# A change to a kernel

A Trainium2 kernel in raw Bass. Each change is traced through the code before it is run; then its result is given, and at the end why.

## The inputs

From the reference program:

~~~python
D_MODEL = 2048
BATCH = 1
SEQ = 256
DEPTH = 2
N_MIXERS = 2
N_ATTN_LAYERS = (DEPTH + 1) // 2
N_CONV_LAYERS = DEPTH // 2
HEAD_DIM = 128
N_HEADS = D_MODEL // HEAD_DIM
N_KV_HEADS = 4
N_REP = N_HEADS // N_KV_HEADS
IDX_HEADS = 16
IDX_DIM = 64
TOPK_MAX = 256
Q_BLOCK = 128
CONV_WIDTH = 3
FFN_HIDDEN = int(math.ceil(8 * D_MODEL / 3 / 256) * 256)
ROPE_THETA = 10000.0
RMS_EPS = 1e-6
Q_COLS = N_HEADS * HEAD_DIM
KV_COLS = N_KV_HEADS * HEAD_DIM
QI_COLS = IDX_HEADS * IDX_DIM
ATTN_IN_COLS = Q_COLS + 2 * KV_COLS + QI_COLS + IDX_DIM + IDX_HEADS
ATTN_SPLITS = (Q_COLS, Q_COLS + KV_COLS, Q_COLS + 2 * KV_COLS,
               Q_COLS + 2 * KV_COLS + QI_COLS, Q_COLS + 2 * KV_COLS + QI_COLS + IDX_DIM)
kernel_name = "hybrid_dsa_shortconv_swiglu"
_drawn_inputs = setup_inputs
def setup_inputs(seed: int = 0) -> dict:
    key = jax.random.key(seed)
    ks = jax.random.split(key, 16)
    f32 = jnp.float32
    def w(k, shape, fan_in):
        return jax.random.normal(k, shape, f32) * (fan_in ** -0.5)
    def gain(k, shape):
        return 1.0 + 0.02 * jax.random.normal(k, shape, f32)
    na, nc = N_ATTN_LAYERS, N_CONV_LAYERS
    return {
        "x": jax.random.normal(ks[0], (BATCH, SEQ, D_MODEL), f32),
        "attn_norm": gain(ks[1], (na, D_MODEL)),
        "attn_w_in": w(ks[2], (na, D_MODEL, ATTN_IN_COLS), D_MODEL),
        "attn_q_norm": gain(ks[3], (na, HEAD_DIM)),
        "attn_k_norm": gain(ks[4], (na, HEAD_DIM)),
        "attn_w_out": w(ks[5], (na, N_HEADS * HEAD_DIM, D_MODEL), N_HEADS * HEAD_DIM),
        "conv_norm": gain(ks[6], (nc, D_MODEL)),
        "conv_w_in": w(ks[7], (nc, D_MODEL, 3 * D_MODEL), D_MODEL),
        "conv_w": w(ks[8], (nc, CONV_WIDTH, D_MODEL), CONV_WIDTH),
        "conv_w_out": w(ks[9], (nc, D_MODEL, D_MODEL), D_MODEL),
        "ffn_norm": gain(ks[10], (DEPTH, D_MODEL)),
        "ffn_w_gate": w(ks[11], (DEPTH, D_MODEL, FFN_HIDDEN), D_MODEL),
        "ffn_w_up": w(ks[12], (DEPTH, D_MODEL, FFN_HIDDEN), D_MODEL),
        "ffn_w_down": w(ks[13], (DEPTH, FFN_HIDDEN, D_MODEL), FFN_HIDDEN),
    }
def setup_inputs(seed=0):
    import zlib
    import numpy as np
    out = dict(_drawn_inputs(seed))
    spreads = {}
    factors = {'attn_q_norm': 8.0, 'attn_k_norm': 8.0, 'conv_norm': 2.828, 'ffn_norm': 3.277}
    for name, (base, spread) in spreads.items():
        noise = np.random.default_rng([zlib.crc32(name.encode()), seed]).standard_normal(out[name].shape)
        drawn = base * np.exp(spread * noise) if base else spread * noise
        out[name] = jnp.asarray(drawn.astype(out[name].dtype))
    for name, factor in factors.items():
        out[name] = (out[name] * factor).astype(out[name].dtype)
    return out
~~~

## The kernel

This version passes the check below. Parts that the changes do not touch are left out, as marked.

~~~python
from contextlib import ExitStack
import numpy as np
import concourse.bass as bass
from concourse import mybir
from concourse.alu_op_type import AluOpType as ALU
ACT = mybir.ActivationFunctionType
F32 = mybir.dt.float32
F32R = mybir.dt.float32r
AX_X = mybir.AxisListType.X
P = 128
TOK = 256
D = 2048
# ... lines 13 to 16 left out
FT = F // P
TOPK = 64
EPS = 1e-6
RING = 4
SLOT = 1024
WIDE, NARROW = 512, 256
# ... lines 23 to 29 left out
S_AO = S_QKV + KV * 12
S_GU0 = S_AO + 4 * 8
S_DN0 = S_GU0 + (FT // 4) * 16
S_CV = S_DN0 + 4 * 22
S_CO = S_CV + 4 * 24
S_GU1 = S_CO + 4 * 8
S_DN1 = S_GU1 + (FT // 4) * 16
S_END = S_DN1 + 4 * 22
BLOCKS = FT // 4
def trunk(nc, x, attn_w_in, attn_w_out, conv_w_in, conv_w_out, w_gate, w_up, w_down,
          gains, head_gains, conv_taps, tables, mats, bounds, out):
    with ExitStack() as ctx:
        def sb(name, shape, dt=F32, stack=ctx):
            return stack.enter_context(nc.sbuf_tensor(name, shape, dt))
        def sem(name):
            return ctx.enter_context(nc.semaphore(name))
        stage = sb("stage", [P, RING, SLOT])
        w_hi = sb("w_hi", [P, RING, SLOT], F32R)
        w_lo = sb("w_lo", [P, RING, SLOT], F32R)
# ... lines 49 to 61 left out
        t_raw = sb("t_raw", [P, 3, WIDE], stack=raw_part)
        raw_part.close()
        sb("gated_colsum_rstd", [P, 3, WIDE])
# ... lines 65 to 70 left out
        t_hi = sb("t_hi", [P, 3, WIDE], F32R, stack=in_ffn)
        t_lo = sb("t_lo", [P, 3, WIDE], F32R, stack=in_ffn)
# ... lines 73 to 139 left out
        loaded = [sem(f"loaded{i}") for i in range(RING)]
        v_loaded = [sem(f"v_loaded{i}") for i in range(RING)]
# ... lines 142 to 147 left out
        xs_ready = sem("xs_ready")
# ... lines 149 to 153 left out
        t_step = sem("t_step")
        t_first = sem("t_first")
        t_high = sem("t_high")
        t_ready = sem("t_ready")
        t_used = sem("t_used")
        p1_taken = sem("p1_taken")
        evicted = sem("evicted")
        res_squared = sem("res_squared")
# ... lines 162 to 223 left out
        hid_made = sem("hid_made")
# ... lines 225 to 263 left out
        MIXED_PAIRS = (3, 6)
        MIXED_K = tuple(2 * kp for kp in MIXED_PAIRS)
# ... lines 266 to 271 left out
        def _(sp):
            def load(n, pos, rows_of, width):
                k = rows_of.shape[0] // P
                if not isinstance(n, int) or n >= RING:
                    sp.wait_ge(lo_done, n - (RING - 1))
                dst = stage[:, pos, 0:k * width].rearrange("p (k n) -> p k n", k=k)
                sp.dma_start(dst, rows_of.rearrange("(k p) n -> p k n", p=P)).then_inc(loaded[pos], 16)
            def load_block(n, w, base, col, width, tiles):
                per = SLOT // width if width >= NARROW else 4
                for s in range(tiles // per):
                    load(n + s, s % RING, w[s * per * P:(s + 1) * per * P, base:][:, bass.ds(col, width)], width)
            def load_x(j):
                sp.dma_start(res[:, :, WIDE * j:WIDE * (j + 1)],
                             x[:, WIDE * j:WIDE * (j + 1)].rearrange("(a p) n -> p a n", p=P)).then_inc(in_x[j], 16)
# ... lines 286 to 289 left out
            for c in range(4):
                rows_of = w_in[c * WIDE:(c + 1) * WIDE, D + 2 * KV * HD:]
                load(S_KI + 2 * c, 2 * c % RING, rows_of[:, IH * ID:IH * ID + ID + IH], ID + IH)
                load(S_KI + 2 * c + 1, (2 * c + 1) % RING, rows_of[:, 0:NARROW], NARROW)
                if c < 2:
                    load_x(c + 2)
            with sp.Fori(1, 4) as i:
                load_block(S_QI + 4 * i, w_in, D + 2 * KV * HD, NARROW * i, NARROW, KT)
            with sp.Fori(0, KV) as g:
                n = S_QKV + 12 * g
                for s in range(4):
                    rows4 = slice(s * 4 * P, (s + 1) * 4 * P)
                    sp.wait_ge(lo_done, n + s - (RING - 1))
                    dst = stage[:, s, :].rearrange("p (k n) -> p k n", k=4)
                    for side, arrived in ((0, loaded[s]), (1, v_loaded[s])):
                        src = w_in[rows4, D + side * KV * HD:][:, bass.ds(HD * g, HD)]
                        sp.dma_start(dst[:, :, side * HD:(side + 1) * HD],
                                     src.rearrange("(k p) n -> p k n", p=P)).then_inc(arrived, 16)
                load_block(n + 4, w_in, 0, WIDE * g, NARROW, KT)
                load_block(n + 8, w_in, NARROW, WIDE * g, NARROW, KT)
            def load_wide(first, w, tiles):
                slots = tiles // 2
                with sp.Fori(0, 2) as i:
                    for u in range(2):
                        for s in range(slots):
                            load(first + 2 * slots * i + u * slots + s, (u * slots + s) % RING,
                                 w[s * 2 * P:(s + 1) * 2 * P, WIDE * u:][:, bass.ds(2 * WIDE * i, WIDE)], WIDE)
            def load_ffn(first, layer):
                with sp.Fori(0, BLOCKS) as i:
                    for s in range(KT // 2):
                        rows2 = slice(2 * s * P, 2 * (s + 1) * P)
                        for side, w in enumerate((w_gate[layer], w_up[layer])):
                            j = 2 * s + side
                            load(first + 16 * i + j, j % RING, w[rows2, :][:, bass.ds(WIDE * i, WIDE)], WIDE)
            load_wide(S_AO, attn_w_out, KT)
            load_ffn(S_GU0, 0)
            load_wide(S_DN0, w_down[0], FT)
            for i in range(4):
                for u, base in enumerate((D, 2 * D, 0)):
                    load_block(S_CV + 24 * i + 8 * u, conv_w_in, base, WIDE * i, WIDE, KT)
            load_wide(S_CO, conv_w_out, KT)
            load_ffn(S_GU1, 1)
            load_wide(S_DN1, w_down[1], FT)
            for j in range(3):
                cols = slice(WIDE * j, WIDE * (j + 1))
                sp.wait_ge(out_ready, j + 1)
                sp.dma_start(out[:, cols].rearrange("(a p) n -> p a n", p=P), res[:, :, cols]).then_inc(stored, 16)
            for a in range(2):
                sp.wait_ge(out_ready, 4 + a)
                sp.dma_start(out[a * P:(a + 1) * P, 3 * WIDE:], res[:, a, 3 * WIDE:]).then_inc(stored, 16)
            sp.wait_ge(stored, 80)
        @block.tensor
        def _(pe):
            def stream(n, banks, width, tiles, moving, ready=None, count=P, place=0, after=None,
                       only=None, every=1):
                per = SLOT // width if width >= NARROW else 4
                step = width if width >= NARROW else count
                for s in only or range(tiles // per):
                    pe.wait_ge(lo_done, n + every * s + 1)
                    for kk in range(per):
                        k = s * per + kk
                        if ready is not None:
# ... lines 352 to 354 left out
                        slot = (place + every * s) % RING
                        last = k == tiles - 1
                        def high(m):
                            at = slice(kk * step + m * P, kk * step + m * P + count)
                            return pe.matmul(ps[0:count, banks[m], :], w_hi[:, slot, at], rhs,
                                             start=k == 0, stop=last)
                        def low(m):
                            at = slice(kk * step + m * P, kk * step + m * P + count)
                            return pe.matmul(ps[0:count, banks[m], TOK:], w_lo[:, slot, at], rhs[:, 0:TOK],
# ... lines 364 to 370 left out
            def stream_rows(n, banks, tiles, operand, ready=None, place=0, after=None, first_half=None):
                for s in range(tiles // 2):
                    pe.wait_ge(lo_done, n + s + 1)
                    slot = (place + s) % RING
                    for kk in range(2):
                        k = 2 * s + kk
                        if ready is not None:
                            ready(k)
                        cols = slice(kk * WIDE, (kk + 1) * WIDE)
                        for a in range(2):
# ... lines 381 to 386 left out
                            if first_half is not None and k == tiles - 1 and a == 0:
# ... lines 388 to 393 left out
            def xs_wait(stage_no):
                def ready(k):
                    if k % 4 == 0:
                        pe.wait_ge(xs_ready, 4 * stage_no + k // 4 + 1)
# ... lines 398 to 410 left out
            def turn_x(j):
                pe.wait_ge(in_x[j], 16)
                if j >= 2:
                    pe.wait_ge(xs_ready, j - 1)
                turn_rows(res[:, :, WIDE * j:WIDE * (j + 1)], X_BANKS[j % 2]).then_inc(res_turned, 1)
            def turn_res(q, j):
                pe.wait_ge(res_added, 4 * (q - 1) + j + 1)
                if j and q == 2:
                    pe.wait_ge(xs_ready, 4 * q + j)
                elif j:
                    pe.wait_ge(x_scaled, 16 * (q // 2) + 4 * j)
                elif q == 1:
                    pe.wait_ge(o_read, 2 * KV)
                elif q == 2:
                    pe.wait_ge(hidden_ready, BLOCKS)
                else:
                    pe.wait_ge(y_ready, 4)
                turn_rows(res[:, :, WIDE * j:WIDE * (j + 1)],
# ... lines 429 to 446 left out
            def score_heads(i):
# ... lines 448 to 451 left out
                for h in range(4):
                    half = slice(ID * (h % 2), ID * (h % 2) + ID)
                    for a, (c0, c1) in enumerate(COLS):
# ... lines 455 to 459 left out
            for c in range(4):
                stream(S_KI, (4,), ID + IH, KT, xs_tile, xs_wait(0), count=ID + IH, only=(c,), every=2)
# ... lines 462 to 464 left out
            pe.wait_ge(xs_ready, 4)
# ... lines 466 to 498 left out
            def logits(p):
# ... lines 500 to 502 left out
                for a, (c0, c1) in enumerate(COLS):
# ... lines 504 to 507 left out
            def turn_prob(p):
                for a, blocks in enumerate((range(4), range(4, 12))):
# ... lines 510 to 522 left out
            def group(g, p, after_kv, after_q01, after_q23):
                n = S_QKV + 12 * g
                if p is None:
# ... lines 526 to 529 left out
                if p is None:
# ... lines 531 to 534 left out
                if p is None:
# ... lines 536 to 541 left out
            with pe.Fori(1, KV) as g:
# ... lines 543 to 557 left out
            def turn_hidden(blocks):
                pe.wait_ge(hid_made, 2 * blocks + 2)
# ... lines 560 to 567 left out
            def x_mixed(s, form):
                return sx[:, s, form, 0:P], sx[:, s, form, P:TOK]
            def half_slot(slot, kk):
                cols = slice(kk * WIDE, (kk + 1) * WIDE)
                return w_hi[:, slot, cols], w_lo[:, slot, cols]
            def plain_pair(n, kp, bank_free, between=None):
                ends = kp == KT // 2 - 1
                for side, products in enumerate((((P2, lambda k: x_half(k, 0)), (P4, lambda k: x_half(k, 1))),
                                                 ((P3, lambda k: x_half(k, 0)), (P8, lambda k: x_half(k, 1))))):
                    slot = (2 * kp + side) % RING
                    pe.wait_ge(lo_done, n + 2 * kp + side + 1)
                    for bank, x_of in products:
                        if kp == 0:
                            bank_free(bank)
                        for kk in range(2):
                            mm = product(bank, x_of(2 * kp + kk), *half_slot(slot, kk),
                                         kp == 0 and kk == 0, ends and kk == 1)
                    mm.then_inc(slot_used, 1)
                    if side == 0 and between is not None:
                        between()
            def mixed_pair(n, kp, units, bank_free):
                s = MIXED_PAIRS.index(kp)
                first, last = s == 0, s == len(MIXED_PAIRS) - 1
                k1, k2 = 2 * kp, 2 * kp + 1
                g, u = 2 * kp % RING, (2 * kp + 1) % RING
                if first:
                    for bank in (P1, P5, P6, P7):
                        bank_free(bank)
                pe.wait_ge(lo_done, n + 2 * kp + 1)
                product(P1, x_half(k1, 0), *half_slot(g, 0), first, last)
                product(P2, x_half(k2, 0), *half_slot(g, 1), False, False).then_inc(slot_used, 1)
                pe.wait_ge(lo_done, n + 2 * kp + 2)
                product(P3, x_mixed(s, 2), *half_slot(u, 1), False, False)
                product(P5, x_mixed(s, 0), *half_slot(u, 0), first, last).then_inc(slot_used, 1)
                pe.wait_ge(t_ready, 2 * units + s + 1)
                product(P6, x_mixed(s, 1), t_hi[:, 1, :], t_lo[:, 1, :], first, last)
                product(P4, x_half(k2, 1), t_hi[:, 2, :], t_lo[:, 2, :], False, False)
                product(P7, x_mixed(s, 3), t_hi[:, 0, :], t_lo[:, 0, :], first, last).then_inc(t_used, 1)
            def ffn(layer, first, q):
                done = BLOCKS * layer
                def free_at_first(bank):
                    if bank in (P2, P4):
                        pe.wait_ge(res_added, 4 * q - 1)
                    elif bank in (P1, P5):
                        pe.wait_ge(res_added, 4 * q)
                    elif bank in (P6, P7):
                        pe.wait_ge(x_scaled, 16 * layer + 16)
                def body(i, first_time):
                    n = first + 16 * i
                    units = done + i
                    def free_later(bank):
                        if bank == P1:
                            pe.wait_ge(p1_taken, units)
                        else:
                            pe.wait_ge(evicted, EVICTS * (units - 1) + EVICT_NO[bank])
                        if bank in (P6, P7):
                            pe.wait_ge(hidden_ready, units)
                    bank_free = free_at_first if first_time else free_later
                    for kp in range(KT // 2):
                        if first_time and kp % 2 == 0:
                            pe.wait_ge(xs_ready, 4 * q + kp // 2 + 1)
                        if kp in MIXED_PAIRS:
                            mixed_pair(n, kp, units, bank_free)
                        elif kp == 1:
                            plain_pair(n, kp, bank_free,
                                       (lambda: turn_res(q, 3)) if first_time else lambda: turn_hidden(units - 1))
                        else:
                            plain_pair(n, kp, bank_free)
                body(0, True)
                with pe.Fori(1, BLOCKS) as i:
                    body(i, False)
# ... lines 639 to 643 left out
            ffn(0, S_GU0, 1)
            for j in range(4):
                if j == 0:
                    pe.wait_ge(p1_taken, BLOCKS)
                    pe.wait_ge(evicted, EVICTS * (BLOCKS - 1) + EVICT_NO[P5])
                elif j == 1:
                    pe.wait_ge(evicted, EVICTS * (BLOCKS - 1) + EVICT_NO[P4])
                else:
                    pe.wait_ge(res_added, 4 + j - 1)
                stream_rows(S_DN0 + 22 * j, LATE_BANKS[j % 2], FT, hs, None if j else hidden_wait(BLOCKS), 22 * j,
                            {2: [(lambda: turn_res(2, j - 1)) if j else lambda: turn_hidden(BLOCKS - 1)]})
            def turn_z(i):
# ... lines 656 to 658 left out
                else:
                    pe.wait_ge(xs_ready, 12)
# ... lines 661 to 684 left out
            for j in range(4):
                if j == 0:
                    pe.wait_ge(z_made, 8)
                elif j == 1:
# ... lines 689 to 693 left out
            ffn(1, S_GU1, 3)
            for j in range(4):
                if j == 0:
                    pe.wait_ge(p1_taken, 2 * BLOCKS)
                    pe.wait_ge(evicted, EVICTS * (2 * BLOCKS - 1) + EVICT_NO[P5])
                elif j == 1:
                    pe.wait_ge(evicted, EVICTS * (2 * BLOCKS - 1) + EVICT_NO[P4])
                else:
                    pe.wait_ge(out_ready, j - 1)
                stream_rows(S_DN1 + 22 * j, LATE_BANKS[j % 2], FT, hs, None if j else hidden_wait(2 * BLOCKS), 22 * j,
                            None if j else {2: [lambda: turn_hidden(2 * BLOCKS - 1)]},
                            half_made if j == 3 else None)
        @block.scalar
        def _(act):
            def split(first, slots, per_loop=0, i=0, at=0, after_first=None):
                for j in range(at, at + slots):
                    n = first + per_loop * i + j
                    if after_first is not None:
                        act.wait_ge(t_first, after_first)
                    act.wait_ge(loaded[j % RING], 16 * ((first + j) // RING + 1) + 16 * (per_loop // RING) * i)
                    if first + j >= RING:
                        act.wait_ge(slot_used, n - (RING - 1))
                    nc.scalar.activation(w_hi[:, j % RING, :], stage[:, j % RING, :], ACT.Copy).then_inc(hi_done, 1)
            def take_cross(banks, dst, n_done, sem_out, count=P):
                act.wait_ge(slot_used, n_done)
                b0, b1 = banks
                nc.scalar.activation(dst, ps[0:count, b0:b1, TOK:], ACT.Copy).then_inc(sem_out, 1)
# ... lines 721 to 724 left out
            def res_square(q, j):
                act.wait_ge(res_added, 4 * (q - 1) + j + 1)
                act.wait_ge(res_squared, 4 + 8 * (q - 1) + 2 * j)
                for a in range(2):
                    nc.scalar.activation(junk_rows[:, a, :], res[:, a, WIDE * j:WIDE * (j + 1)], ACT.Square,
                                         accum_out=ss[:, q, a, j:j + 1]).then_inc(res_squared, 1)
# ... lines 731 to 736 left out
            def forms_high(q, j):
                done = 4 * (q // 2) + j
                act.wait_ge(res_turned, 4 * q + j + 1)
                act.wait_ge(mixed_step, 4 * (2 * (q // 2) + j // 2))
                act.wait_ge(xs_ready, 4 * q + j)
# ... lines 742 to 745 left out
                act.wait_ge(x_scaled, 4 * done + 4)
# ... lines 747 to 754 left out
            def steps_between(first, slots, steps, per_loop=0, i=0, at=0):
                for j in range(slots):
                    split(first, 1, per_loop, i, at + j)
# ... lines 758 to 761 left out
            for j in range(4):
                res_high(0, j, X_BANKS[j % 2])
                for n in (2 * j, 2 * j + 1):
                    act.wait_ge(loaded[n % RING], 16 * (n // RING + 1))
                    if n >= RING:
                        act.wait_ge(slot_used, n - (RING - 1))
                    w = START_WIDTHS[n % 2]
                    nc.scalar.activation(w_hi[:, n % RING, 0:w], stage[:, n % RING, 0:w], ACT.Copy).then_inc(hi_done, 1)
                if j == 0:
                    for dst, src in ((tab, tables), (mat_a, mats[:, 2:7, :]), (bound, bounds), (hgain, head_gains),
                                     (taps, conv_taps)):
                        act.dma_start(dst.ap(), src).then_inc(in_small, 16)
            for a in range(2):
                for h in range(2):
                    if a or h:
                        act.wait_ge(res_squared, 2 * a + h)
                    nc.scalar.activation(square[:, :, :].rearrange("p m t -> p (m t)"),
                                         res[:, a, 2 * WIDE * h:2 * WIDE * (h + 1)], ACT.Square,
                                         accum_out=ss[:, 0, a, h:h + 1]).then_inc(res_squared, 1)
# ... lines 781 to 794 left out
            def qkv_halves(g, u):
                if u == 0 and isinstance(g, int):
# ... lines 797 to 800 left out
            def gain_k(g):
                act.wait_ge(qkv_scaled, 3 * g + 1)
                if isinstance(g, int):
# ... lines 804 to 809 left out
            def gain_q(g, u):
                act.wait_ge(qkv_scaled, 3 * g + 2 + u)
                if u == 0 and isinstance(g, int):
                    act.wait_ge(qi_ready, 4)
                elif not isinstance(g, int) or g:
# ... lines 815 to 838 left out
            def copy_pt(p):
                for a, (c0, c1) in enumerate(((0, 512), (512, 1536))):
# ... lines 841 to 854 left out
            def group(g, steps):
                for j in range(12):
                    if j < RING:
# ... lines 858 to 866 left out
            with act.Fori(1, KV) as g:
# ... lines 868 to 877 left out
            def take_p1(units, n):
                act.wait_ge(slot_used, n + 2 * MIXED_PAIRS[-1] + 1)
                act.wait_ge(t_ready, 2 * units + 2)
# ... lines 881 to 891 left out
            def mixed_high(count):
                act.wait_ge(t_step, 3 * count + 3)
                nc.scalar.activation(t_hi[:, :, :], t_raw[:, :, :], ACT.Copy).then_inc(t_high, 1)
            def ffn(layer, first, q):
                done = BLOCKS * layer
                def unit_steps(i):
                    n = first + 16 * i
                    return {0: [lambda: take_p1(done + i, n)], 2: [lambda: silu(done + i, q)],
                            6: [lambda: hidden_high(done + i, i)]}
                def unit(i, steps):
                    for j in range(16):
                        s = MIXED_PAIRS.index(j // 2) if j // 2 in MIXED_PAIRS else None
                        count = None if s is None else 2 * (done + i) + s
                        split(first, 1, 16, i, j, None if s is None or j % 2 == 0 else count + 1)
                        if s is not None and j % 2:
                            mixed_high(count)
                        for step in steps.get(j, ()):
                            step()
                unit(0, merged(norm_steps(q, 3), {10: [lambda: act.wait_ge(rs_ready, q)]}))
                with act.Fori(1, BLOCKS) as i:
                    unit(i, unit_steps(i - 1))
                return unit_steps(BLOCKS - 1)
            def project(first, q, tiles, before):
                slots = tiles // 2
                for j in range(4):
                    steps_between(first, slots, norm_steps(q, j - 1) if j else before, at=slots * j)
# ... lines 918 to 949 left out
            before = ffn(0, S_GU0, 1)
# ... lines 951 to 953 left out
            before = ffn(1, S_GU1, 3)
# ... lines 955 to 957 left out
        def _(dve):
            tt = nc.vector.tensor_tensor
            def split(first, slots, per_loop=0, i=0, at=0):
                for j in range(at, at + slots):
                    n = first + per_loop * i + j
                    dve.wait_ge(hi_done, n + 1)
                    p = j % RING
                    tt(w_lo[:, p, :], stage[:, p, :], f32(w_hi[:, p, :]), ALU.subtract).then_inc(lo_done, 1)
            def steps_between(first, slots, steps, per_loop=0, i=0, at=0):
                for j in range(slots):
                    split(first, 1, per_loop, i, at + j)
                    for step in steps.get(j, ()):
                        step()
            def stat_sum_step(no):
                dve.wait_ge(res_squared, 4)
# ... lines 973 to 980 left out
            def res_low(q, j, bank=TURN_BANK):
                for m in range(4):
                    k = 4 * j + m
                    dve.wait_ge(res_hi, 8 * q + 4 * j + 2 * (m // 2) + 2)
                    ins = nc.vector.scalar_tensor_tensor(
                        xs[:, k, TOK:], ps[:, bank + m // 2, TOK * (m % 2):TOK * (m % 2 + 1)], gain[:, q, k:k + 1],
                        f32(xs[:, k, 0:TOK]), ALU.mult, ALU.subtract)
                ins.then_inc(xs_ready, 1)
            def forms_low(q, j):
                dve.wait_ge(x_hi, 4 * (q // 2) + j + 1)
                ins = tt(xs[:, 4 * j:4 * j + 4, TOK:], scaled[:, :, :], f32(xs[:, 4 * j:4 * j + 4, 0:TOK]), ALU.subtract)
                if j % 2 == 0:
                    ins.then_inc(xs_ready, 1)
            def mix_x(q, j):
                if j == 3:
                    dve.wait_ge(t_ready, 2 * BLOCKS * (q // 2) + 1)
# ... lines 997 to 1002 left out
                tt(mixed[:, 1, :], mixed[:, 0, :], a11, ALU.subtract).then_inc(mixed_step, 1)
                dve.wait_ge(mixed_step, step + 2)
                tt(mixed[:, 2, :], a12, mixed[:, 1, :], ALU.subtract).then_inc(mixed_step, 1)
                tt(mixed[:, 3, :], a11, a21, ALU.subtract).then_inc(mixed_step, 1)
            def mixed_x_low(q, j):
                dve.wait_ge(mixed_hi, 2 * (q // 2) + j // 2 + 1)
                tt(sx[:, j // 2, :, P:TOK], mixed, f32(sx[:, j // 2, :, 0:P]), ALU.subtract).then_inc(xs_ready, 1)
            def res_add(q, j, n_done):
                dve.wait_ge(slot_used, n_done)
                b = (LATE_BANKS if q == 2 else ROW_BANKS)[j % 2][0]
                now = res[:, :, WIDE * j:WIDE * (j + 1)]
                tt(now, now, ps[:, b:b + 2, :], ALU.add).then_inc(res_added, 1)
            def ss_sum(q):
                dve.wait_ge(res_squared, 4 + 8 * q)
# ... lines 1017 to 1031 left out
            def project(first, q, tiles, before):
                slots = tiles // 2
                for j in range(4):
                    steps_between(first, slots, before, at=slots * j)
                    before = norm_steps(q, j, first + slots * (j + 1))
                return before
            dve.wait_ge(in_gain, 16)
            for j in range(4):
                res_low(0, j, X_BANKS[j % 2])
                for n in (2 * j, 2 * j + 1):
                    dve.wait_ge(hi_done, n + 1)
                    p, w = n % RING, START_WIDTHS[n % 2]
                    tt(w_lo[:, p, 0:w], stage[:, p, 0:w], f32(w_hi[:, p, 0:w]), ALU.subtract).then_inc(lo_done, 1)
# ... lines 1045 to 1080 left out
            def add_scores(i):
                dve.wait_ge(wt_ready, 1)
                dve.wait_ge(rel_done, i + 1)
                for h in range(4):
                    for a, (c0, c1) in enumerate(COLS):
# ... lines 1086 to 1089 left out
            def top(count):
                dve.wait_ge(top_step, count)
# ... lines 1092 to 1094 left out
            def top_rounds(rounds):
                for r in rounds:
                    for a, (c0, c1) in enumerate(COLS):
                        top(max(1, 4 * r + a))
                        nc.vector.max(top8[:, r, a, :], score[:, c0:c1]).then_inc(top_step, 1)
                    for a, (c0, c1) in enumerate(COLS):
# ... lines 1101 to 1111 left out
            def qkv_sum(g, u):
# ... lines 1113 to 1115 left out
                if not isinstance(g, int) or g:
# ... lines 1117 to 1142 left out
            def logit(p):
# ... lines 1144 to 1147 left out
                for a, (c0, c1) in enumerate(COLS):
# ... lines 1149 to 1153 left out
                    dve.wait_ge(logit_ready, 8 * p + 4 * a + 4)
                    nc.vector.tensor_reduce(peak[:, a, :], heads(prob, a), AX_X, ALU.max).then_inc(peak_done, 1)
                    dve.wait_ge(peak_done, 2 * p + a + 1)
                    nc.vector.tensor_scalar(npeak[:, a, :], peak[:, a, :], -1.0, None, ALU.mult).then_inc(npeak_done, 1)
            def normalise(p):
                for a, (c0, c1) in enumerate(COLS):
                    dve.wait_ge(exp_done, 8 * p + 4 * a + 4)
                    nc.vector.reciprocal(rden[:, a, :], den[:, a, :]).then_inc(rden_done, 1)
                    dve.wait_ge(rden_done, 2 * p + a + 1)
                    tt(heads(prob, a), heads(prob, a), per_tile(rden[:, a, :], c1 - c0), ALU.mult).then_inc(prob_ready, 1)
            def out_low(p):
                tiles = bass.ds(4 * p, 4)
                for a in range(2):
                    dve.wait_ge(o_hi, 2 * p + a + 1)
                    tt(hs[:, tiles, TOK + a * P:TOK + (a + 1) * P], ps[:, 4 + a, :].rearrange("p (h q) -> p h q", h=4),
                       f32(hs[:, tiles, a * P:(a + 1) * P]), ALU.subtract).then_inc(o_read, 1)
            def kv_q01_steps(g):
                return {7: [lambda: qkv_sum(g, 0)], 11: [lambda: qkv_sum(g, 1)]}
            def head_steps(p, at):
                steps = ([lambda: qkv_sum(p, 2)], [lambda: rope_k(p), lambda: sin_q(p, 0)],
                         [lambda: sin_q(p, 1), lambda: rope_q(p)], [lambda: logit(p)], [lambda: normalise(p)],
                         [lambda: out_low(p)])
                return merged(*({slot: some} for slot, some in zip(at, steps)))
            index_steps = {5: [lambda: stat_sum_step(0)], 6: [ki_sum, lambda: rstd_step(0), ki_scale],
                           7: [lambda: qi_sum(0)], 9: [ki_rope],
                           10: [lambda: qi_rope(0)], 11: [lambda: qi_sum(1)], 12: [lambda: add_scores(0)],
                           14: [lambda: qi_rope(1)], 15: [lambda: qi_sum(2)]}
            steps_between(S_QI, INDEX_SLOTS - 4, {at - 4: some for at, some in index_steps.items()}, at=4)
            steps_between(S_QKV, 12, merged(
                kv_q01_steps(0),
                {0: [lambda: add_scores(1)], 2: [lambda: qi_rope(2)], 3: [lambda: qi_sum(3)],
                 4: [lambda: add_scores(2)], 6: [lambda: qi_rope(3)],
                 7: [lambda: add_scores(3), bound_scores], 8: [lambda: top_rounds((0,))],
                 9: [lambda: top_rounds((1,))], 10: [lambda: top_rounds((2,))],
                 11: [lambda: top_rounds((3,))]}))
            steps_between(S_QKV + 12, 12, merged(
                kv_q01_steps(1), head_steps(0, (1, 3, 5, 6, 8, 11)),
                {2: [lambda: top_rounds((4, 5))], 4: [lambda: top_rounds((6,))],
                 5: [lambda: top_rounds((7,)), make_mask]}))
            with dve.Fori(2, KV) as g:
                steps_between(S_QKV, 12, merged(kv_q01_steps(g), head_steps(g - 1, (1, 3, 5, 6, 8, 11))), 12, g)
            last_head_steps = head_steps(KV - 1, (1, 1, 1, 5, 5, 7))
            def add_in(dst, bank, src, count):
                tt(dst, ps[:, bank, :], src, ALU.add).then_inc(evicted, 1)
                dve.wait_ge(evicted, count)
            def take_mixed(units):
                dve.wait_ge(t_used, 2 * units + 2)
                dve.wait_ge(p1_taken, units + 1)
                at = EVICTS * units
                add_in(act_rows[:, 0, :], P6, gate_rows[:, 0, :], at + 1)
                add_in(act_rows[:, 1, :], P7, act_rows[:, 0, :], at + 2)
                add_in(act_rows[:, 0, :], P5, act_rows[:, 0, :], at + 3)
            def take_gate(units, n):
                dve.wait_ge(slot_used, n + KT - 1)
                at = EVICTS * units
                add_in(gate_rows[:, 0, :], P2, gate_rows[:, 0, :], at + 4)
                add_in(gate_rows[:, 1, :], P4, act_rows[:, 1, :], at + 5)
                add_in(act_rows[:, 1, :], P5, act_rows[:, 1, :], at + 6)
            def take_up(units, n):
                dve.wait_ge(slot_used, n + KT)
                at = EVICTS * units
                add_in(act_rows[:, 0, :], P3, act_rows[:, 0, :], at + 7)
                add_in(act_rows[:, 1, :], P8, act_rows[:, 1, :], at + 8)
            def hid(units, q):
                for a in range(2):
                    dve.wait_ge(silu_done, 2 * units + a + 1)
                    nc.vector.scalar_tensor_tensor(act_rows[:, a, :], act_rows[:, a, :], rs[:, q, a:a + 1],
                                                   gate_rows[:, a, :], ALU.mult, ALU.mult).then_inc(hid_made, 1)
            def hidden_low(units, fb):
                dve.wait_ge(hidden_hi, units + 1)
# ... lines 1224 to 1243 stand in the diff
            def ffn(layer, first, q, before):
                done = BLOCKS * layer
                def unit_steps(i):
                    n = first + 16 * i
                    return {0: [lambda: take_mixed(done + i)], 1: [lambda: take_gate(done + i, n), lambda: take_up(done + i, n)],
                            3: [lambda: hid(done + i, q)]}
                def unit(i, steps, after_sums=None):
# ... lines 1251 to 1263 stand in the diff
                            mixed_low(count)
                        for step in steps.get(j, ()):
                            step()
                unit(0, before)
                with dve.Fori(1, BLOCKS) as i:
                    unit(i, unit_steps(i - 1), lambda: hidden_low(done + i - 1, i - 1))
                last = BLOCKS - 1
                return merged(unit_steps(last), {6: [lambda: hidden_low(done + last, last)]})
            def z_mult(i):
                dve.wait_ge(slot_used, S_CV + 24 * i + 16)
                dve.wait_ge(c_taken, 2 * i + 2)
                if i:
                    dve.wait_ge(z_turned, i)
                for a in range(2):
                    nc.vector.scalar_tensor_tensor(act_rows[:, a, :], ps[:, LATE_BANKS[1][a], :], rs[:, 2, a:a + 1],
                                                   gate_rows[:, a, :], ALU.mult, ALU.mult).then_inc(z_made, 1)
            def conv_taps(i, t):
                dve.wait_ge(z_copied, i + 1)
                if i == 0 and t == 0:
                    dve.wait_ge(zeros_set, 1)
                for m in range(4):
                    tap = taps[:, t, 4 * i + m:4 * i + m + 1]
                    src = z[:, m, t:t + TOK]
                    if t == 0:
                        ins = nc.vector.tensor_scalar(ytap[:, m, :], src, tap, None, ALU.mult)
                    else:
                        dve.wait_ge(tap_step, 12 * i + 4 * t + m - 3)
                        ins = nc.vector.scalar_tensor_tensor(ytap[:, m, :], src, tap, ytap[:, m, :],
                                                             ALU.mult, ALU.add)
                    ins.then_inc(tap_step, 1)
            def conv_gate(i):
                dve.wait_ge(b_turned, i + 1)
                dve.wait_ge(tap_step, 12 * i + 12)
                if i:
                    dve.wait_ge(y_hi, i)
                tt(y_full[:, :, :], ytap[:, :, :],
                   ps[:, TURN_BANK:TURN_BANK + 2, :].rearrange("p b (m t) -> p (b m) t", m=2),
                   ALU.mult).then_inc(y_done, 1)
            def conv_low(i):
                dve.wait_ge(y_hi, i + 1)
                tt(hs[:, 4 * i:4 * i + 4, TOK:], y_full[:, :, :], f32(hs[:, 4 * i:4 * i + 4, 0:TOK]),
                   ALU.subtract).then_inc(y_ready, 1)
            def b_steps(i):
                return {0: [lambda: conv_taps(i, 2)], 5: [lambda: conv_gate(i)], 7: [lambda: conv_low(i)]}
            def set_zeros():
                nc.vector.memset(z[:, :, 0:2], 0.0).then_inc(zeros_set, 1)
            def conv(before):
                before = merged(before, {3: [set_zeros]})
                for i in range(4):
                    steps_between(S_CV, 24, merged(before, {19: [lambda: z_mult(i)], 22: [lambda: conv_taps(i, 0)],
                                                            23: [lambda: conv_taps(i, 1)]}), at=24 * i)
                    before = b_steps(i)
                return b_steps(3)
            before = project(S_AO, 1, KT, last_head_steps)
            before = ffn(0, S_GU0, 1, before)
            before = project(S_DN0, 2, FT, before)
            before = conv(before)
            before = project(S_CO, 3, KT, before)
            before = ffn(1, S_GU1, 3, before)
            def out_add(j, halves=slice(0, 2)):
                if j < 3:
                    dve.wait_ge(slot_used, S_DN1 + 22 * (j + 1))
                elif halves.start == 0:
                    dve.wait_ge(half_made, 1)
                else:
                    dve.wait_ge(slot_used, S_END)
                b = LATE_BANKS[j % 2][0]
                now = res[:, halves, WIDE * j:WIDE * (j + 1)]
                tt(now, now, ps[:, b + halves.start:b + halves.stop, :], ALU.add).then_inc(out_ready, 1)
            for j in range(4):
                steps_between(S_DN1, 22, {3: [lambda: out_add(j - 1)]} if j else before, at=22 * j)
            out_add(3, slice(0, 1))
            out_add(3, slice(1, 2))
        @block.gpsimd
        def _(pool):
            pool.memset(eps[:, 0:1], EPS).then_inc(const_set, 1)
            pool.memset(eps[:, 1:2], EPS * HD).then_inc(const_set, 1)
            pool.wait_ge(in_small, 80)
            def cos_products(g):
                pool.wait_ge(k_gained, g + 1)
                if not isinstance(g, int):
                    pool.wait_ge(s_made, 2 * g)
                nc.gpsimd.tensor_tensor(kr[:, :], k_gn[:, :], COS_H, ALU.mult).then_inc(k_cos, 1)
                pool.wait_ge(q_gained, 2 * g + 2)
                nc.gpsimd.tensor_tensor(qr[:, :, :], gated[:, :, :], bcast(COS_H, 4), ALU.mult).then_inc(q_cos, 1)
# ... lines 1349 to 1354 stand in the diff
    for at, dim in ((0, HD), (2, ID)):
        inv = np.float32(1.0) / np.float32(10000.0) ** (np.arange(0, dim, 2, dtype=np.float32) / np.float32(dim))
        angle = (pos[None, :] * inv[:, None]).astype(np.float32).astype(np.float64)
        rows = np.arange(P) % (dim // 2)
        tables[:, at] = np.cos(angle)[rows]
        tables[:, at + 1] = np.sin(angle)[rows]
    def rotation(dim):
        r = np.zeros((P, P), np.float32)
        for m in range(P):
            first = m % dim < dim // 2
            r[m + dim // 2 if first else m - dim // 2, m] = -1.0 if first else 1.0
        return r
    dup = np.zeros((P, P), np.float32)
    for m in range(P):
        dup[m % ID, m] = 1.0
    dup_rot = np.zeros((P, P), np.float32)
    rot = rotation(ID)
    for m in range(P):
        dup_rot[:ID, m] = rot[:ID, m % ID]
    mats = np.stack([np.eye(P, dtype=np.float32), np.full((P, P), 1.0 / D, np.float32),
                     np.full((P, P), 1.0 / HD, np.float32), rotation(HD), rotation(ID), dup, dup_rot], axis=1)
    bounds = np.zeros((P, 2, 384), np.float32)
    for a, (c0, c1) in enumerate(COLS):
        query = a * P + np.arange(P)[:, None]
        key = np.arange(c1 - c0)[None, :]
        bounds[:, 0, c0:c1] = np.where(key <= query, np.float32(-FILL), np.float32(FILL))
        bounds[:, 1, c0:c1] = np.where(key <= query, np.float32(0.0), np.float32(DROP))
    return tables, np.ascontiguousarray(mats), bounds
def kernel(x, attn_norm, attn_w_in, attn_q_norm, attn_k_norm, attn_w_out, conv_norm, conv_w_in, conv_w,
           conv_w_out, ffn_norm, ffn_w_gate, ffn_w_up, ffn_w_down):
    import concourse.bacc as bacc
    from concourse.bass_utils import run_bass_kernel_spmd
    def by_partition(a):
        a = np.asarray(a).reshape(-1, KT, P)
        return np.ascontiguousarray(a.transpose(2, 0, 1))
    x, attn_norm, conv_norm, ffn_norm = (np.asarray(a) for a in (x, attn_norm, conv_norm, ffn_norm))
    tables, mats, bounds = shape_constants()
    arrays = {
        "x": x[0],
        "attn_w_in": attn_w_in[0], "attn_w_out": attn_w_out[0],
        "conv_w_in": conv_w_in[0], "conv_w_out": conv_w_out[0],
        "w_gate": ffn_w_gate, "w_up": ffn_w_up, "w_down": ffn_w_down,
        "gains": by_partition(np.stack([attn_norm[0], ffn_norm[0], conv_norm[0], ffn_norm[1]])),
        "head_gains": np.stack([np.asarray(attn_q_norm)[0], np.asarray(attn_k_norm)[0]], axis=1),
        "conv_taps": by_partition(np.asarray(conv_w)[0]),
        "tables": tables, "mats": mats, "bounds": bounds,
    }
    arrays = {f"in_{k}": np.ascontiguousarray(v) for k, v in arrays.items()}
    nc = bacc.Bacc("TRN2", target_bir_lowering=False, num_devices=1)
    args = [nc.dram_tensor(k, v.shape, mybir.dt.from_np(v.dtype), kind="ExternalInput").ap() for k, v in arrays.items()]
    out = nc.dram_tensor("out", (TOK, D), F32, kind="ExternalOutput").ap()
    trunk(nc, *args, out)
    r = run_bass_kernel_spmd(nc, [arrays], core_ids=[0])
    return np.asarray(r.results[0]["out"]).reshape(1, TOK, D)
~~~

## The check

Each version is built for the chip and then run in the instruction-level simulator with its race detector on. The run must end, and the outputs must be finite and agree with the reference within bounds. A version can fail by a data race, a semaphore race, a deadlock, NaN or inf, wrong values, a read of memory that it has not written, or a refusal by the build. The simulator fills memory that was never written with NaN and refuses most reads of bytes that still belong to an earlier tile.

## Change 1, to the kernel above

~~~diff
--- before.py
+++ after.py
@@ -1224,20 +1224,6 @@
                 tiles = bass.ds(4 * fb, 4)
                 tt(hs[:, tiles, TOK:], ps[:, FFN_TURN:FFN_TURN + 2, :].rearrange("p b (m t) -> p (b m) t", m=2),
                    f32(hs[:, tiles, 0:TOK]), ALU.subtract).then_inc(hidden_ready, 1)
-            def mix_weights(first, i, j, count):
-                for jj in (j, j + 1):
-                    dve.wait_ge(loaded[jj % RING], 16 * ((first + jj) // RING + 1) + 64 * i)
-                if not isinstance(count, int) or count:
-                    dve.wait_ge(t_used, count)
-                b11, b21 = (stage[:, j % RING, k * WIDE:(k + 1) * WIDE] for k in range(2))
-                b12, b22 = (stage[:, (j + 1) % RING, k * WIDE:(k + 1) * WIDE] for k in range(2))
-                t3, t2, t4 = (t_raw[:, form, :] for form in range(3))
-                tt(t3, b22, b12, ALU.subtract).then_inc(t_step, 1)
-                tt(b12, b12, b11, ALU.subtract).then_inc(t_first, 1)
-                dve.wait_ge(t_first, count + 1)
-                tt(t2, b22, b12, ALU.subtract).then_inc(t_step, 1)
-                dve.wait_ge(t_step, 3 * count + 2)
-                tt(t4, b21, t2, ALU.subtract).then_inc(t_step, 1)
             def mixed_low(count):
                 dve.wait_ge(t_high, count + 1)
                 tt(t_lo[:, :, :], t_raw[:, :, :], f32(t_hi[:, :, :]), ALU.subtract).then_inc(t_ready, 1)
@@ -1251,13 +1237,10 @@
                     for j in range(16):
                         s = MIXED_PAIRS.index(j // 2) if j // 2 in MIXED_PAIRS else None
                         count = None if s is None else 2 * (done + i) + s
-                        if s is not None and j % 2 == 0:
-                            if isinstance(i, int) and s == 0:
+                        if s == 0 and j % 2 == 0:
+                            if isinstance(i, int):
                                 dve.wait_ge(res_squared, 4 + 8 * q)
-                            if s == 0 and after_sums is not None:
-                                dve.wait_ge(hid_made, 2 * (done + i))
-                            mix_weights(first, i, j, count)
-                            if s == 0 and after_sums is not None:
+                            if after_sums is not None:
                                 after_sums()
                         split(first, 1, 16, i, j)
                         if s is not None and j % 2:
@@ -1349,6 +1332,39 @@
             cos_products(0)
             with pool.Fori(1, KV) as g:
                 cos_products(g)
+            def sub(dst, a, b):
+                return nc.gpsimd.tensor_tensor(dst, a, b, ALU.subtract)
+            def mix_weights(first, i, j, count):
+                for jj in (j, j + 1):
+                    pool.wait_ge(loaded[jj % RING], 16 * ((first + jj) // RING + 1) + 64 * i)
+                if not isinstance(count, int) or count:
+                    pool.wait_ge(t_used, count)
+                b11, b21 = (stage[:, j % RING, k * WIDE:(k + 1) * WIDE] for k in range(2))
+                b12, b22 = (stage[:, (j + 1) % RING, k * WIDE:(k + 1) * WIDE] for k in range(2))
+                t3, t2, t4 = (t_raw[:, form, :] for form in range(3))
+                sub(t3, b22, b12).then_inc(t_step, 1)
+                sub(b12, b12, b11).then_inc(t_first, 1)
+                pool.wait_ge(t_first, count + 1)
+                sub(t2, b22, b12).then_inc(t_step, 1)
+                pool.wait_ge(t_step, 3 * count + 2)
+                sub(t4, b21, t2).then_inc(t_step, 1)
+            def ffn(layer, first, q):
+                done = BLOCKS * layer
+                def unit(i):
+                    for s, kp in enumerate(MIXED_PAIRS):
+                        count = 2 * (done + i) + s
+                        if isinstance(i, int):
+                            pool.wait_ge(xs_ready, 4 * q + 2 + 2 * s)
+                        elif s == 0:
+                            pool.wait_ge(hid_made, 2 * (done + i))
+                        if not isinstance(count, int) or count:
+                            pool.wait_ge(t_ready, count)
+                        mix_weights(first, i, 2 * kp, count)
+                unit(0)
+                with pool.Fori(1, BLOCKS) as i:
+                    unit(i)
+            ffn(0, S_GU0, 1)
+            ffn(1, S_GU1, 3)
 def shape_constants():
     tables = np.zeros((P, 4, TOK), np.float32)
     pos = np.arange(TOK, dtype=np.float32)
~~~

### Trace

1. The diff, hunk by hunk.
 - Hunk 1 removes `mix_weights` from the Vector queue. It read `stage`, wrote `t_raw`, rewrote `b12` inside `stage`, waited on `loaded`, `t_used`, `t_first`, `t_step`, and incremented `t_step` and `t_first`.
 - Hunk 2 (Vector `unit`) drops the call and the `hid_made` wait in front of it. The `res_squared` wait for integer `i` and the call of `after_sums()` stay, at j = 6 only.
 - Hunk 3 adds `sub`, `mix_weights` and `ffn` to the GpSimd queue, after `cos_products`. Its waits are `xs_ready`, `hid_made`, `t_ready`, `loaded`, `t_used`, `t_first`, `t_step`. Buffers: `stage`, `t_raw`. It is called for layers 0 and 1.

2. Operand legality. Every `sub` has fp32 operands in SBUF: `stage` is `[P, RING, SLOT]` and `t_raw` is `[P, 3, WIDE]`. Each slice is [128, 512] from partition 0. No PSUM is touched, so the rule that GpSimd cannot reach PSUM is respected. `k * WIDE` up to 1024 equals `SLOT`, so bounds hold.

3. Counts of `t_step` and `t_first`. For unit 0, s = 0: count = 0; t3 brings `t_step` to 1, `b12` brings `t_first` to 1, t2 brings `t_step` to 2, the wait is for 2, t4 brings it to 3. `mixed_high(0)` waits for 3. For s = 1: count = 1, the inner wait is for 5 and ACT waits for 6. For the last unit of layer 0 count is 2*BLOCKS - 1, and layer 1 continues from 2*BLOCKS. GpSimd is now the only incrementer of both. The numbers agree.

4. Does `t_raw` get overwritten before its readers finish? `mixed_high` and `mixed_low` read it, and `mixed_low` increments `t_ready` at its end. GpSimd waits for `t_ready` >= count, so at count = 1 the first set has been consumed by Vector, whose subtraction itself waited on `t_high`. `t_hi` and `t_lo` are protected from PE by `pool.wait_ge(t_used, count)`, passed on through `t_step` and `t_high`. This direction is ordered.

5. Could the new waits form a cycle? In unit 0 of layer 0, s = 0 needs `xs_ready` 6, which comes from the forms for j = 0 and 1, produced before this unit. It then needs loads 6 and 7, gated by `lo_done` first+3 and first+4. For s = 1, `xs_ready` 8 needs `mixed_x_low(1, 3)`, and `mix_x` at j = 3 waits for `t_ready` 1, which s = 0 supplies. The exact slots of those steps are in left-out lines. From the printed lines, Vector now reaches j = 8 to 12 without needing s = 1, so no cycle shows.

6. Removed Vector waits. The `res_squared` wait of 4 + 8*q used to precede the first `t_raw` write; GpSimd has only `xs_ready` 4*q + 2 plus the loads. Whether ACT's `junk_rows` shares bytes with `t_raw` is decided by left-out lines, so this stays open. `hid_made` for later units is repeated by the `elif s == 0` branch.

7. Now the ring. What keeps `stage` slot 2 alive while GpSimd reads it? Take unit 0, j = 6: `b11, b21` are the halves of `stage[:, 2, :]`. Readers are `sub(b12, b12, b11)` and, last, `sub(t4, b21, t2)`. The next writer of slot 2 is the load with j = 10, n = first + 10, whose only wait is `sp.wait_ge(lo_done, n - (RING - 1))`, that is first + 7.

8. Who brings `lo_done` to first + 7? The Vector `split` of j = 6: `dve.wait_ge(hi_done, n + 1)`, then the subtraction from `stage` slot 2. `hi_done` first + 7 comes from ACT's split of j = 6, called with `None if s is None or j % 2 == 0`. For even j this is None, so ACT does not wait on `t_first` there. It waits on `loaded[2]` and on `slot_used` from PE for first + 3. PE reaches first + 3 with plain pairs, which need nothing from GpSimd's work on this pair.

9. Does Vector wait for GpSimd before splitting j = 6? In the old code `mix_weights(first, i, j, count)` preceded `split` on the same queue, so the reads of `b11` and `b21` came before the `lo_done` increment. In the new code only `res_squared` or `after_sums()` stands there. `mixed_low` waits on GpSimd through `t_high`, but at j = 7, after `lo_done` first + 7 has been raised. Thus the DMA of j = 10 into slot 2 may start as soon as that split completes, with no path from t4's read of `b21` to it.

10. Can timing alone keep them apart? Both GpSimd and ACT/Vector start from the same `loaded` on slot 2, but GpSimd also needs slot 3 loaded, then does four dependent two-input subtractions. The Trainium skill, on the GPSIMD engine, puts two-input work at about 2.6 cycles per element, so 512 elements take over 1 µs each, t4 being fourth. The ACT and Vector splits are two instructions that need only slot 2. Nothing makes GpSimd win.

11. The odd slot. Slot 3 holds `b12, b22`. ACT's split of j = 7 waits for `t_first` count + 1, so it sees the rewritten `b12`. But `sub(t2, b22, b12)` is issued after `t_first` and nothing ties it to `lo_done` first + 8, which releases load j = 11 into slot 3. That load can overlap t2's read as well.

12. A middle unit, i = 5, s = 1: j = 12 in slot 0, next load is first + 16*6 + 0, waiting for `lo_done` first + 16*5 + 13, raised by the Vector split of j = 12. GpSimd's t4 read of slot 0 is again outside that chain. In the last unit of layer 0 the follow-up load into slot 0 belongs to `S_DN0`, with the same wait form.

13. Is there a hidden completion path through PE? `slot_used` gates ACT's rewriting of `w_hi`, not the stage loads. PE waits on `t_ready` only inside the mixed pair, after the loads in question were allowed. This closes the search for an ordering edge: there is none.

14. Weighing. The sure fault is the missing edge from GpSimd's reads of `stage` to the queue's refill of the same ring slot, met first at unit 0 of layer 0. If it strikes in time it would also spoil values, but a race detector meets the unordered read and write first. The open alias in step 6 would be a data race too. The expected result is a data race in SBUF.

Verdict before the run: it fails with a data race (chance of passing: 4 in 100).

### Result

The version failed with a data race.

~~~text
RaceCondition: Single-core race (core 0)
WRITE(stage) without proper synchronization with prior op READ(stage) which is Pool instruction #17, but this WRITE is only synchronized with Pool instructions through #15. The current op is SDMA packets on HWDGE queue of SP (qSPDynamicHW) engines 0,1,2,3,4,5,6,7,8,9,10,11,12,13,14,15 (#131 on engine 0).
Prior Instruction I-12359 :  PL TensorTensor out=[dt.float32@stage_set+3072:[[4096, 128], [1, 512]]] in=[dt.float32@stage_set+3072:[[4096, 128], [1, 512]], dt.float32@stage_set+2048:[[4096, 128], [1, 512]]] op=AluOpType.subtract  update:S[t_first]++1
Current Instruction I-450 :  SP DMACopy out=[dt.float32@stage_set+2048:[[4096, 128], [512, 2], [1, 512]], R64[SP_bcreg0_lo:SP_bcreg0_hi]] in=[dt.float32@in_w_gate_set:R[SP_tmp_448][[5632, 128], [720896, 2], [1, 512]], R64[SP_bcreg0_lo:SP_bcreg0_hi]] queue=qSPDynamicHW mode=Copy oob_is_err=True cce_op=AluOpType.bypass single_packet=False ant_dge_precooked=True  update:S[loaded2]+=16
~~~

## Trying a fix

Step 9 found it: SP's refill of `stage` slot 2 (`loaded2`, offset 2048) is unordered after Pool #17, the `b12` rewrite reading `b11`. Steps 11 and 12 cover slots 3 and 0. SP must wait for `t_step`; Pool also regains the `res_squared` wait of step 6.

~~~diff
--- before.py
+++ after.py
@@ -321,5 +321,8 @@
                         for side, w in enumerate((w_gate[layer], w_up[layer])):
                             j = 2 * s + side
+                            if j == 2 * MIXED_PAIRS[0] + RING:
+                                sp.wait_ge(t_step, 6 * (BLOCKS * layer + i) + 3)
                             load(first + 16 * i + j, j % RING, w[rows2, :][:, bass.ds(WIDE * i, WIDE)], WIDE)
+                    sp.wait_ge(t_step, 6 * (BLOCKS * layer + i) + 6)
             load_wide(S_AO, attn_w_out, KT)
             load_ffn(S_GU0, 0)
@@ -1355,4 +1358,5 @@
                         count = 2 * (done + i) + s
                         if isinstance(i, int):
+                            pool.wait_ge(res_squared, 4 + 8 * q)
                             pool.wait_ge(xs_ready, 4 * q + 2 + 2 * s)
                         elif s == 0:
~~~

Each set ends at `t_step` 6u + 3 or 6u + 6, after all four subtractions. The first wait guards loads j = 10 and 11; the second guards the next slots 0 and 1, `S_DN0` and `S_DN1` included. All sixteen loads precede the second wait, so Vector can still supply `xs_ready`. Vector already needs the same `res_squared` count at j = 6. A buffer alias in left-out lines, or another hidden race, remains the main risk. Chance of passing: 82 in 100.

The patched version passed the check.

The run confirms that the patched order ends the race without deadlock; it did not go to a chip. The two `t_step` waits cure it. "Pool also regains" is wrong: Pool never had that wait, Vector did. No run tests it alone, so its need is unproven, and where `xs_ready` is supplied rests on left-out lines. SP now holds later loads behind the subtractions. A `t_step` wait before Vector's even split is another possible place, so SP need not be the one that waits. It is free of deadlock only if Vector supplies `xs_ready` 4*q + 4 before it splits j = 12, which rests on left-out lines.

## Why change 1 failed

The deciding rule is in the code's semaphores: a load may refill a slot once the count it waits for covers all reads of the old bytes and all earlier writes to the slot. In the passing kernel `mix_weights` stood before `split` on Vector and ended with t4, issued after its `t_step` wait, so `lo_done` spoke for those reads too.

A chip could be harmed too: the Trainium skill's architecture overview says engines are ordered only by semaphores, and that DMA uses separate SBUF ports, so nothing else holds the refill back (not run).

The trace in hindsight. Steps 7 to 9 decided it, with the right slot, load and missing edge; they stress t4's read of `b21`, while the message names the earlier read of `b11`, under the same gap.

Step 6 is false in "GpSimd has only `xs_ready` 4*q + 2 plus the loads": in layer 1 count is 2*BLOCKS, so it also waits for `t_ready` and `t_used` at that value. In step 10's "four dependent two-input subtractions" no other one reads t3's result: t3 only has to read the old `b12` before its rewrite, and the chain of results is b12, t2, t4. Step 10 is false in "need only slot 2": ACT's split also waits on `slot_used`, as step 8 says. Step 2 is false in "`k * WIDE` up to 1024": `k` is 0 or 1, so it is the slice end `(k + 1) * WIDE` that reaches 1024; the bounds still hold.

Steps 5 and 6 rested on left-out lines. The patched version's pass shows no deadlock in the simulator. It cannot settle the `junk_rows` alias of step 6, because that version gives Pool the `res_squared` wait. Step 11's slot 3 is covered by the wait before the load of j = 10, since SP issues j = 11 after it.

To carry over. When reads of a DMA ring slot move from the queue whose increment releases the slot to another engine, check that the refill still waits for the last moved read, through that increment or directly, including for the slots whose own split had no wait on that engine.
